# A change to a kernel

A Trainium2 kernel in raw Bass. Each change is traced through the code before it is run; then its result is given, and at the end why.

## The inputs

From the reference program:

~~~python
D_MODEL = 1024
BATCH = 1
SEQ = 256
DEPTH = 2
CHUNK = 64
Q_BLOCK = 128
ROPE_THETA = 500000.0
NORM_EPS = 1e-6
NEG_INF = -1e30
N_EVEN = (DEPTH + 1) // 2
N_ODD = DEPTH // 2
H_A = 8
Q_LORA = 256
KV_LORA = 128
NOPE_A = 64
ROPE_A = 32
V_A = 64
H_B = 8
DH_B = 64
ROT_B = DH_B // 4
H_IDX = 8
D_IDX = 32
ROT_IDX = D_IDX // 4
TOPK_MAX = 256
EVEN_SPLIT_SIZES = (Q_LORA, KV_LORA, ROPE_A, H_B * DH_B, H_B * DH_B, H_B * DH_B, H_IDX * D_IDX, D_IDX, H_IDX)
IN_EVEN = sum(EVEN_SPLIT_SIZES)
MIX_EVEN = H_A * V_A + H_B * DH_B
H_C = 8
DH_C = 64
ROT_C = DH_C // 4
IN_ODD = 3 * H_C * 2 * DH_C
MIX_ODD = H_C * 2 * DH_C
D_FF = 2816
N_EXP = 8
TOP_E = 2
D_FF_E = 3584
kernel_name = 'hybrid_mla_dsa_diffattn_moe_streaming'
_drawn_inputs = setup_inputs
def setup_inputs(seed: int = 0) -> dict:
    key = jax.random.key(seed)
    keys = jax.random.split(key, 32)
    kl = [keys[i] for i in range(32)]
    f32 = jnp.float32
    def w(i, shape, fan_in):
        return jax.random.normal(kl[i], shape, f32) * fan_in ** -0.5
    def gain(i, shape):
        return 1.0 + 0.02 * jax.random.normal(kl[i], shape, f32)
    E, O = N_EVEN, N_ODD
    return {
        'x': jax.random.normal(kl[0], (BATCH, SEQ, D_MODEL), f32),
        'ev_norm_mix': gain(1, (E, D_MODEL)),
        'ev_w_in': w(2, (E, D_MODEL, IN_EVEN), D_MODEL),
        'ev_g_q_lat': gain(3, (E, Q_LORA)),
        'ev_w_uq': w(4, (E, Q_LORA, H_A * (NOPE_A + ROPE_A)), Q_LORA),
        'ev_g_kv_lat': gain(5, (E, KV_LORA)),
        'ev_w_ukv': w(6, (E, KV_LORA, H_A * (NOPE_A + V_A)), KV_LORA),
        'ev_g_idx_k': gain(7, (E, D_IDX)),
        'ev_w_out': w(8, (E, MIX_EVEN, D_MODEL), MIX_EVEN),
        'ev_norm_ffn': gain(9, (E, D_MODEL)),
        'ev_w_gate': w(10, (E, D_MODEL, D_FF), D_MODEL),
        'ev_w_up': w(11, (E, D_MODEL, D_FF), D_MODEL),
        'ev_w_down': w(12, (E, D_FF, D_MODEL), D_FF),
        'od_norm_mix': gain(13, (O, D_MODEL)),
        'od_w_qkv': w(14, (O, D_MODEL, IN_ODD), D_MODEL),
        'od_lambda_q1': 0.1 * jax.random.normal(kl[15], (O, DH_C), f32),
        'od_lambda_k1': 0.1 * jax.random.normal(kl[16], (O, DH_C), f32),
        'od_lambda_q2': 0.1 * jax.random.normal(kl[17], (O, DH_C), f32),
        'od_lambda_k2': 0.1 * jax.random.normal(kl[18], (O, DH_C), f32),
        'od_g_sub': gain(19, (O, 2 * DH_C)),
        'od_w_out': w(20, (O, MIX_ODD, D_MODEL), MIX_ODD),
        'od_norm_ffn': gain(21, (O, D_MODEL)),
        'od_w_router': w(22, (O, D_MODEL, N_EXP), D_MODEL),
        'od_w_gate_e': w(23, (O, N_EXP, D_MODEL, D_FF_E), D_MODEL),
        'od_w_up_e': w(24, (O, N_EXP, D_MODEL, D_FF_E), D_MODEL),
        'od_w_down_e': w(25, (O, N_EXP, D_FF_E, D_MODEL), D_FF_E),
        'final_norm': gain(26, (D_MODEL,)),
    }
def setup_inputs(seed=0):
    import zlib
    import numpy as np
    out = dict(_drawn_inputs(seed))
    spreads = {}
    factors = {'ev_g_q_lat': 3.838,
     'od_norm_mix': 2.691,
     'final_norm': 22.131,
     'od_lambda_k1': 3.233,
     'od_lambda_k2': 5.143,
     'od_g_sub': 3.308,
     'od_norm_ffn': 3.071}
    for name, (base, spread) in spreads.items():
        noise = np.random.default_rng([zlib.crc32(name.encode()), seed]).standard_normal(out[name].shape)
        drawn = base * np.exp(spread * noise) if base else spread * noise
        out[name] = __import__('jax').numpy.asarray(drawn.astype(out[name].dtype))
    for name, factor in factors.items():
        out[name] = (out[name] * factor).astype(out[name].dtype)
    return out
~~~

## The kernel

This version passes the check below. Parts that the changes do not touch are left out, as marked.

~~~python
import math
from contextlib import ExitStack
import concourse.bass as bass
from concourse import mybir
ALU = mybir.AluOpType
ACT = mybir.ActivationFunctionType
AX = mybir.AxisListType
F32 = mybir.dt.float32
F32R = mybir.dt.float32r
I32 = mybir.dt.int32
U32 = mybir.dt.uint32
P = 128
S, D = 256, 1024
T = S // P
KC = D // P
# ... lines 16 to 24 left out
D_FF, D_FF_E, N_EXP = 2816, 3584, 8
IN_EVEN = 2248
C_Q, C_KV, K_ROPE, Q_B, K_B, V_B, Q_I, K_I, W_I = 0, 256, 384, 416, 928, 1440, 1952, 2208, 2240
# ... lines 28 to 30 left out
IN_COLS = [(C_Q, Q_B), (Q_I, IN_EVEN), (Q_B, K_B), (K_B, V_B), (V_B, Q_I)]
LAMBDA_INIT = 0.8 - 0.6 * math.exp(-0.3)
RAW, HL = 7, 3
TW = 2048
# ... lines 35 to 37 left out
FFN_STEPS = 6
# ... lines 39 to 41 left out
AHEAD = 3
E_STEPS = D_FF_E // 512
JOB = 6 * E_STEPS
MAX_OVER = 3
COLS = N_EXP + MAX_OVER + 1
SLOTS = COLS * P
FILL_FFN, FILL_QKV, FILL_MOE = 8, 24, 40
QKV_COLS = [0, 1024, 2048, 512, 1536, 2560]
# ... lines 50 to 52 left out
G_MIX0, G_QL, G_KV, G_FFN0, G_MIX1, G_SUB, G_FFN1, N_GAINS = 0, 8, 10, 11, 19, 27, 28, 36
K_ID, K_IOTA, K_TRI, K_HID, K_E, N_CONST = 0, 128, 256, 384, 768, 776
# ... lines 55 to 73 left out
def trunk(nc, a):
    x_in, consts_in, rope_in, out = a["x"], a["consts"], a["rope"], a["out"]
    with ExitStack() as ctx:
        base = 16512
        limit = 229368
        def at(name, offset, shape, dt=F32):
            return nc.alloc_sbuf_tensor_at(name, shape, dt, offset=offset).ap()
        top = [base]
        def sb(name, shape, dt=F32):
            size = 4
            for n in shape[1:]:
                size *= n
            o = top[0]
            top[0] = (o + size + 31) // 32 * 32
            assert top[0] <= limit, (name, top[0])
            return at(name, o, shape, dt), o
        def sem(name):
            return ctx.enter_context(nc.semaphore(name))
        raw, _ = sb("raw", [P, RAW, TW])
        w_hi, _ = sb("w_hi", [P, HL, TW], F32R)
        w_lo, _ = sb("w_lo", [P, HL, TW], F32R)
        x, _ = sb("x_sb", [P, T, D])
        xt_hi, xt_at = sb("xt_hi", [P, KC, S], F32R)
        xt_lo, _ = sb("xt_lo", [P, KC, S], F32R)
        z, z_at = sb("z", [P, T, ZW])
# ... lines 99 to 105 stand in the diff
        cst, _ = sb("cst", [P, N_CONST])
        rope, _ = sb("rope_sb", [P, T, N_ROT])
        key_mask, _ = sb("key_mask", [P, T, S])
        gains, _ = sb("gains", [P, N_GAINS])
        stat, _ = sb("stat", [P, 96])
        sums, _ = sb("sums", [P, 64])
        peak, _ = sb("peak", [P, 4, 2])
        recip, _ = sb("recip", [P, 8])
        top8, _ = sb("top8", [P, 8])
        over, _ = sb("over", [P, 5], I32)
        rows, _ = sb("rows", [P, 2 * T], U32)
        x_rows = nc.dram_tensor("x_rows", [SLOTS, D], F32, kind="Internal").ap()
        xn = at("xn", z_at + 16384, [P, T, D])
# ... lines 119 to 122 left out
        qb_t = at("qb_t", xt_at + 4096, [P, 4, S])
        kb_t = at("kb_t", xt_at + 12288, [P, 4, S])
        ob_hi = at("ob_hi", qk_at, [P, 4, S], F32R)
        ob_lo = at("ob_lo", qk_at + 4096, [P, 4, S], F32R)
        rope_tmp = at("rope_tmp", ka_at + 2048, [P, 2, 2 * T * H * DH // 8])
        oc_hi = at("oc_hi", qa_at, [P, 4, S], F32R)
        oc_lo = at("oc_lo", qa_at + 4096, [P, 4, S], F32R)
        last_hi = at("last_hi", z_at + 16384, [P, 2, S], F32R)
        last_lo = at("last_lo", z_at + 18432, [P, 2, S], F32R)
# ... lines 132 to 144 stand in the diff
        sel_t = at("sel_t", qa_at + 9216, [P, S], F32R)
        ident_r = at("ident_r", qa_at + 10240, [P, P], F32R)
        place = at("place", qa_at + 10752, [P, T, COLS])
        gate = at("gate", qa_at + 10752 + 96, [P, T, COLS])
        place_now = at("place_now", qa_at + 10944, [P, T])
# ... lines 150 to 156 stand in the diff
        wr_lo = at("wr_lo", pr_at + 4608, [P, KC, N_EXP], F32R)
        final_gain = at("final_gain", pr_at, [P, D])
# ... lines 159 to 170 stand in the diff
        cst_landed = sem("cst_landed")
        mix_landed = sem("mix_landed")
        small_landed = sem("small_landed")
        raw_landed = [sem(f"raw_landed{i}") for i in range(RAW)]
# ... lines 175 to 177 left out
        ones_set = sem("ones_set")
# ... lines 179 to 183 left out
        src_ready = sem("src_ready")
        fill_t = sem("fill_t")
        fill_hi = sem("fill_hi")
        fill_lo = sem("fill_lo")
        inv_ready = sem("inv_ready")
# ... lines 189 to 200 left out
        x_added = sem("x_added")
# ... lines 202 to 204 left out
        v_step = sem("v_step")
# ... lines 206 to 226 left out
        f_thi = sem("f_thi")
        f_tlo = sem("f_tlo")
        f_add = sem("f_add")
        xn_split = sem("xn_split")
# ... lines 231 to 240 stand in the diff
        routed = sem("routed")
        m_silu = sem("m_silu")
        m_h = sem("m_h")
        m_t = sem("m_t")
        m_thi = sem("m_thi")
        m_tlo = sem("m_tlo")
        sel_ready = sem("sel_ready")
        gathered = sem("gathered")
        xg_hi_ready = sem("xg_hi_ready")
        xg_lo_ready = sem("xg_lo_ready")
# ... lines 251 to 259 left out
        gain_row_landed = sem("gain_row_landed")
        rows_scaled = sem("rows_scaled")
# ... lines 262 to 272 left out
        def pre_tiles():
            t = []
            def in_tile(q, half):
                c0, c1 = IN_COLS[q]
# ... lines 277 to 313 left out
        def _(sp):
# ... lines 315 to 356 left out
        def _(act):
# ... lines 358 to 365 left out
            def job_hi(j, i):
                g = T_MOE + i
                act.wait_ge(raw_landed[g % RAW], j * (16 * JOB // RAW) + 16 * (g // RAW + 1))
                act.wait_ge(tile_used, j * JOB + g - HL + 1)
                act.activation(w_hi[:, g % HL, :], raw[:, g % RAW, :], ACT.Copy).then_inc(hi_ready, 1)
# ... lines 371 to 405 left out
            def fill_block(b, gain):
                for k in range(2):
                    filled[1] += 1
                    act.wait_ge(fill_t, filled[1])
                    for c in range(4 * k, 4 * k + 4):
                        act.activation(xt_hi[:, c, b * P:b * P + P], B[block_bank(b, k)][:, (c % 4) * P:(c % 4 + 1) * P], ACT.Copy,
                                       scale=gains[:, gain(c):gain(c) + 1]).then_inc(fill_hi, 1)
            def fill_o(layer, half, b):
                dst = (xt_hi, ob_hi, oc_hi, ob_hi)[2 * layer + half]
                act.wait_ge(o_t, 4 * layer + 2 * half + b + 1)
                act.activation(dst[:, 0:4, b * P:b * P + P], B[o_bank(half, b)].rearrange("p (c t) -> p c t", c=4), ACT.Copy,
                               scale=gains[:, G_SUB:G_SUB + 1] if layer else 1.0).then_inc(o_filled_hi, 1)
# ... lines 418 to 429 left out
            for k in range(2):
                act.wait_ge(lat_t, k + 1)
                for c in range(2 * k, min(2 * k + 2, 3)):
                    act.activation(lat_hi[:, c, :], B[4 + k][:, (c % 2) * S:(c % 2 + 1) * S], ACT.Copy,
                                   scale=gains[:, G_QL + c:G_QL + c + 1]).then_inc(lat_filled_hi, 1)
# ... lines 435 to 542 left out
            def head_squares(g):
                b, half = g % 2, g // 2
                act.wait_ge(o_out, 4 + g + 1)
                for h in range(4):
# ... lines 547 to 549 left out
                    act.activation(z[:, b, D:D + 2 * DH], o, ACT.Square, scale=(2 * DH) ** -0.5,
                                   accum_out=stat[:, HEAD_MS + 4 * g + h:HEAD_MS + 4 * g + h + 1]).then_inc(o_squares, 1)
            act.wait_ge(lam_dots, 2)
            act.activation(stat[:, LAM:LAM + 2], stat[:, LAM:LAM + 2], ACT.Exp).then_inc(lam_exp, 1)
            attend_even(beside_even)
            fill_o(0, 1, 0)
            hi_part(T_FFN)
            fill_o(0, 1, 1)
            fill_block(0, lambda c: G_FFN0 + c)
# ... lines 559 to 564 stand in the diff
            act.wait_ge(inv_ready, 3)
            for n in range(FFN_STEPS + 1):
                g, u, d = ffn_tiles(n)
                w = 512 if n < FFN_STEPS - 1 else 256
# ... lines 569 to 571 left out
                if g:
                    act.wait_ge(tile_used, T_FFN + g[-1] + 1)
                    for b in range(T):
                        if n:
                            act.wait_ge(f_h, 2 * n)
                        act.activation(sg[:, b, 0:w], B[b][:, 0:w], ACT.Silu, scale=stat[:, 2 + b:3 + b]).then_inc(f_silu, 1)
# ... lines 578 to 580 left out
                if d:
                    c = 4 if n < FFN_STEPS else 2
                    for b in range(T):
                        act.wait_ge(f_t, 2 * (n - 1) + b + 1)
                        dst, bank = (ht_hi, B[4]) if n < FFN_STEPS else (last_hi, B[4 - b])
                        act.activation(dst[:, 0:c, b * P:b * P + P], bank[:, 0:c * P].rearrange("p (c t) -> p c t", c=c),
                                       ACT.Copy).then_inc(f_thi, 1)
# ... lines 588 to 599 left out
            act.wait_ge(inv_ready, 4)
# ... lines 601 to 629 left out
            def beside_second(i):
# ... lines 631 to 636 left out
                    hi_part(T_OUT1 + 2)
                elif i == 6:
                    fill_o(1, 0, 1)
                elif i == 8:
# ... lines 641 to 646 stand in the diff
            hi_part(T_OUT1 + 3)
# ... lines 648 to 673 stand in the diff
                    act.wait_ge(gathered, j * 2 + 2 + k + 1)
                    act.activation(xg_hi[:, 4 * k:4 * k + 4, :], B[1 + 2 * k].rearrange("p (c t) -> p c t", c=4), ACT.Copy)\
                       .then_inc(xg_hi_ready, 1)
# ... lines 677 to 683 stand in the diff
                    g, u, d = job_tiles(n)
                    for i in g + u:
                        if i >= AHEAD:
                            job_hi(j, i)
# ... lines 688 to 704 left out
                for i in range(AHEAD):
                    if i:
                        act.wait_ge(tile_used, j * JOB + T_MOE + JOB - 2 + i)
                        act.activation(y_hi[:, 512 * (i - 1):512 * i], B[4 + i][:, :], ACT.Copy).then_inc(y_hi_ready, 1)
                    job_hi(j + 1, i)
                take_turned(j + 1)
            act.wait_ge(routed, 1)
# ... lines 712 to 714 left out
            act.wait_ge(added, n_over * 4 + 4 * N_EXP + 1)
# ... lines 716 to 718 left out
        def _(pool):
# ... lines 720 to 725 left out
            pool.dma_start(g_idx, a["ev_g_idx_k"].to_broadcast([P, D_IDX])).then_inc(small_landed, 16)
            for k, name in enumerate(("od_lambda_q1", "od_lambda_k1", "od_lambda_q2", "od_lambda_k2")):
                pool.dma_start(lam_in[:, k], a[name].to_broadcast([P, DH])).then_inc(small_landed, 16)
            pool.memset(ones[:, :], 1.0).then_inc(ones_set, 1)
# ... lines 730 to 734 left out
            def rotate(qk, n):
# ... lines 736 to 747 left out
                pool.tensor_tensor(x2, x2, t1, ALU.add).then_inc(qk_roped, 1)
            rotate(z[:, :, Q_B:V_B].rearrange("p b (n d) -> p b n d", n=2 * H), 2 * H)
            pool.wait_ge(x_added, 1)
# ... lines 751 to 754 left out
            def rotate_unit(k):
                c0 = QKV_COLS[k]
# ... lines 757 to 760 left out
            for n in range(2 * H):
                u, nk = 4 * H + n, P * (n // 4 % 2 + 1)
                pool.wait_ge(coef_ready, n + 1)
                p_0, p_1 = pr[:, u % 3, 0:nk], pr[:, u % 3, S:S + nk]
                pool.tensor_scalar(p_1, p_1, stat[:, COEF + n:COEF + n + 1], None, ALU.mult).then_inc(weighed, 1)
                pool.wait_ge(weighed, n + 1)
                pool.tensor_tensor(p_0, p_0, p_1, ALU.add).then_inc(mixed, 1)
                if n == 6:
                    rotate_unit(3)
                elif n == 7:
                    rotate_unit(4)
            pool.wait_ge(o_out, 8)
# ... lines 773 to 784 stand in the diff
            for b in range(T):
                for k in range(2):
                    pool.indirect_dma_start(x_rows, bass.IndirectOffsetOnAxis(ap=rows[:, 2 * b + k:2 * b + k + 1], axis=0), xn[:, b], None)\
                        .then_inc(rows_sent, 16)
        @block.vector
        def _(dve):
            steps = [0]
            def link(ins):
                steps[0] += 1
                ins.then_inc(v_step, 1)
                dve.wait_ge(v_step, steps[0])
            def lo_part(i):
                size = size_of[i]
                dve.wait_ge(hi_ready, i + 1)
                dve.tensor_tensor(w_lo[:, i % HL, 0:size], raw[:, i % RAW, 0:size], w_hi[:, i % HL, 0:size].bitcast(F32),
                                  ALU.subtract).then_inc(lo_ready, 1)
            def job_lo(j, i):
                g = T_MOE + i
                dve.wait_ge(hi_ready, j * JOB + g + 1)
                dve.tensor_tensor(w_lo[:, g % HL, :], raw[:, g % RAW, :], w_hi[:, g % HL, :].bitcast(F32), ALU.subtract)\
                   .then_inc(lo_ready, 1)
            counts = {"squares": 0, "root": 0, "chunks": 0, "inverse": 0}
            def inverse_root(c0, n, squared, scale=1.0):
                counts["squares"] += squared
                dve.wait_ge(squares, counts["squares"])
                dve.tensor_scalar(stat[:, c0:c0 + n], stat[:, c0:c0 + n], scale, EPS, ALU.mult, ALU.add).then_inc(var_ready, 1)
                counts["root"] += 1
                dve.wait_ge(root_ready, counts["root"])
# ... lines 813 to 822 stand in the diff
                    counts["chunks"] += len(mine)
                    dve.wait_ge(fill_hi, counts["chunks"])
                    for c in mine:
                        scale = 1.0 if gain is None else gains[:, gain(c):gain(c) + 1]
                        dve.scalar_tensor_tensor(xt_lo[:, c, :], B[4 + g][:, (c % 2) * S:(c % 2 + 1) * S], scale,
                                                 xt_hi[:, c, :].bitcast(F32), ALU.mult, ALU.subtract).then_inc(fill_lo, 1)
            def qkv_unit(k):
                c0 = QKV_COLS[k]
# ... lines 831 to 833 left out
            def in_unit(q):
                c0, c1 = IN_COLS[q]
# ... lines 836 to 838 left out
            def fill_block(b, gain):
                for k in range(2):
                    counts["chunks"] += 4
                    dve.wait_ge(fill_hi, counts["chunks"])
                    for c in range(4 * k, 4 * k + 4):
                        dve.scalar_tensor_tensor(xt_lo[:, c, b * P:b * P + P], B[block_bank(b, k)][:, (c % 4) * P:(c % 4 + 1) * P],
                                                 gains[:, gain(c):gain(c) + 1], xt_hi[:, c, b * P:b * P + P].bitcast(F32),
                                                 ALU.mult, ALU.subtract).then_inc(fill_lo, 1)
            def fill_o(layer, half, b):
                hi, dst = ((xt_hi, xt_lo), (ob_hi, ob_lo), (oc_hi, oc_lo), (ob_hi, ob_lo))[2 * layer + half]
                hi, dst = hi[:, 0:4, b * P:b * P + P].bitcast(F32), dst[:, 0:4, b * P:b * P + P]
                src = B[o_bank(half, b)].rearrange("p (c t) -> p c t", c=4)
                dve.wait_ge(o_filled_hi, 4 * layer + 2 * half + b + 1)
                if layer:
                    dve.scalar_tensor_tensor(dst, src, gains[:, G_SUB:G_SUB + 1], hi, ALU.mult, ALU.subtract).then_inc(o_filled_lo, 1)
                else:
                    dve.tensor_tensor(dst, src, hi, ALU.subtract).then_inc(o_filled_lo, 1)
            def add_out(layer, b):
                for q in range(2):
# ... lines 858 to 861 left out
                    part = x[:, b, 512 * q:512 * q + 512]
                    dve.tensor_tensor(part, B[2 * q + b][:, :], part, ALU.add).then_inc(x_added, 1)
            def rotate(v, n, f, col):
# ... lines 865 to 869 left out
                tmp = (sc[:, 2, 0:size], sc[:, 2, S:S + size]) if size <= S else (sc[:, 0, 0:size], sc[:, 1, 0:size])
# ... lines 871 to 961 left out
            def leave_even(g):
                dst = o_a[:, g] if g < 2 else z[:, g - 2, Q_B:K_B]
# ... lines 964 to 1020 left out
            def add_down(n, tiles):
                for half in range(2):
                    dve.wait_ge(tile_used, T_FFN + tiles[min(half, len(tiles) - 1)] + 1)
                    for b in range(T):
# ... lines 1025 to 1027 left out
                        part = x[:, b, 512 * half:512 * half + 512]
# ... lines 1029 to 1068 left out
            def add_last(b):
                for half in range(2):
# ... lines 1071 to 1075 left out
                    part = x[:, b, 512 * half:512 * half + 512]
# ... lines 1077 to 1117 left out
            def head_norm(g0, n):
# ... lines 1119 to 1122 left out
                dve.tensor_tensor(mean, mean, recip[:, 0:4 * n], ALU.add).then_inc(var_ready, 1)
                counts["root"] += 1
                dve.wait_ge(root_ready, counts["root"])
                dve.reciprocal(mean, mean).then_inc(inv_ready, 1)
                counts["inverse"] += 1
                dve.wait_ge(inv_ready, counts["inverse"])
# ... lines 1129 to 1163 left out
                elif i == 9:
                    head_norm(2, 1)
            attend_odd(1, beside_second)
            fill_o(1, 1, 0)
# ... lines 1168 to 1183 stand in the diff
            def take_next(j):
                for k in range(2):
# ... lines 1186 to 1199 stand in the diff
            def pair(c):
                return small(c).rearrange("p (b e) -> p b e", b=T)
            lg, top, gap, pick = pair(0), pair(16), small(32, 2), small(40, 4).rearrange("p (b k) -> p b k", b=T)
            chose, mix, tmp, spot, pick_0 = pair(48), pair(64), pair(80), pair(96), pair(184)
# ... lines 1204 to 1237 stand in the diff
            for b in range(T):
# ... lines 1239 to 1262 stand in the diff
            dve.tensor_scalar(first_row, iota_e, float(P), -1.0, ALU.mult, ALU.add)
            link(dve.tensor_tensor(moved, rank, iota_e, ALU.subtract))
            link(dve.tensor_scalar(moved, moved, float(P), float((N_EXP - 2) * P), ALU.mult, ALU.add))
            for b in range(T):
                dve.scalar_tensor_tensor(moved_of[:, b], spot[:, b], float(P), moved, ALU.is_gt, ALU.mult)
                link(dve.tensor_tensor(row_of[:, b], spot[:, b], first_row, ALU.add))
            link(dve.tensor_tensor(row_of, row_of, moved_of, ALU.add))
            for b in range(T):
                for k, one in enumerate((pick_0, tmp)):
# ... lines 1272 to 1278 stand in the diff
                for n in range(E_STEPS + 1):
                    g, u, d = job_tiles(n)
                    for i in g + u:
                        if i >= AHEAD:
                            job_lo(j, i)
                    if n == E_STEPS:
                        job_lo(j, d[0])
                    if d:
                        dve.wait_ge(m_thi, j * E_STEPS + n)
                        dve.tensor_tensor(ht_lo[:, :, turned(n - 1)], B[4].rearrange("p (c t) -> p c t", c=4),
                                          ht_hi[:, :, turned(n - 1)].bitcast(F32), ALU.subtract).then_inc(m_tlo, 1)
# ... lines 1290 to 1305 left out
                for k in range(2):
                    dve.wait_ge(y_hi_ready, j * 2 + k + 1)
                    dve.tensor_tensor(y_lo[:, 512 * k:512 * k + 512], B[5 + k][:, :],
                                      y_hi[:, 512 * k:512 * k + 512].bitcast(F32), ALU.subtract).then_inc(y_lo_ready, 1)
                    if k == 0:
                        job_lo(j + 1, 0)
                for k in range(4):
                    b, half = k % 2, k // 2
                    part = x[:, b, 512 * half:512 * half + 512]
# ... lines 1315 to 1331 left out
        def _(pe):
            def three(out_ap, l_hi, l_lo, r_hi, r_lo, first, last):
                pe.matmul(out_ap, l_hi, r_hi, start=first, stop=False)
                pe.matmul(out_ap, l_hi, r_lo, start=False, stop=False)
                return pe.matmul(out_ap, l_lo, r_hi, start=False, stop=last)
# ... lines 1337 to 1677 left out
            def turn_heads(first, half, qk):
                c0 = D * qk + 512 * half
# ... lines 1680 to 1763 left out
            all_of(out_half(1, 1, 0, 1))
            fill_o(1, 1, 1)
            all_of(out_half(1, 1, 1, 0))
# ... lines 1767 to 1799 stand in the diff
                    for c in range(4 * half, 4 * half + 4):
                        m = pe.transpose(B[1 + 2 * half][:, (c % 4) * P:(c % 4 + 1) * P], xg_tok[:, c * P:c * P + P], ident)
                    m.then_inc(gathered, 1)
            def turn_sel(j):
                pe.wait_ge(sel_ready, j + 1)
# ... lines 1805 to 1814 stand in the diff
                def products(tiles, bank):
                    for k, i in enumerate(tiles):
                        g = T_MOE + i
                        pe.wait_ge(hi_ready, j * JOB + g + 1)
                        for c in range(4):
                            kc = 4 * k + c
                            with_hi(B[bank][:, :], xg_hi[:, kc, :], xg_lo[:, kc, :], hi_of(g, c, 512), kc == 0)
# ... lines 1822 to 1835 left out
                pe.wait_ge(xg_lo_ready, j + 1)
# ... lines 1837 to 1865 left out
                for k in range(4):
                    b, half = k % 2, k // 2
                    pe.wait_ge(y_lo_ready, j * 2 + half + 1)
                    for part in (y_hi, y_lo):
                        m = pe.matmul(B[SCATTER_BANKS[k]][:, :], sel_t[:, b * P:b * P + P], part[:, 512 * half:512 * half + 512],
                                      start=(part is y_hi), stop=(part is y_lo))
# ... lines 1872 to 1877 stand in the diff
    return nc
SCATTER_BANKS = [7, 4, 5, 6]
def turn_bank(g):
# ... lines 1881 to 1924 left out
~~~

## The check

Each version is built for the chip and then run in the instruction-level simulator with its race detector on. The run must end, and the outputs must be finite and agree with the reference within bounds. A version can fail by a data race, a semaphore race, a deadlock, NaN or inf, wrong values, a read of memory that it has not written, or a refusal by the build. The simulator fills memory that was never written with NaN and refuses most reads of bytes that still belong to an earlier tile. The race detector takes semaphore waits and drains, with what follows from them, as order. Queue order serves between TensorE's matmuls and transposes, except in the row-tile case below; on another engine it does not order a compute instruction's write after an earlier compute instruction's read, whatever the distance. It also counts as data races, when nothing orders them, two engines on one PSUM bank and 32-partition quadrant, reads included; two matmuls from different row tiles of one tiling mode into one bank and quadrant; and two Pool instructions in which different Q7 cores both read or both write the same 16 partitions, the cores being counted from each operand's start partition. A wait on an engine's compute instruction covers its earlier compute instructions. Most reads of SBUF or PSUM bytes last written under another tensor's name are refused, padding included.

## Change 1, to the kernel above

~~~diff
--- before.py
+++ after.py
@@ -99,7 +99,7 @@
         qa, qa_at = sb("qa", [P, T, H, NOPE + ROPE_A])
         ka, ka_at = sb("ka", [P, T, H, NOPE + ROPE_A])
         qk_t, qk_at = sb("qk_t", [P, 2, KC, S])
-        idx_t, _ = sb("idx_t", [P, 3, S])
+        idx_t, idx_at = sb("idx_t", [P, 3, S])
         sc, sc_at = sb("sc", [P, 3, 512])
         pr, pr_at = sb("pr", [P, 3, 512])
         pt, _ = sb("pt", [P, 2, 2, P])
@@ -132,13 +132,13 @@
         ht_hi = at("ht_hi", z_at + 8192, [P, 4, S], F32R)
         ht_lo = at("ht_lo", z_at + 12288, [P, 4, S], F32R)
         o_a = at("o_a", qa_at, [P, T, 512])
-        xn_hi = at("xn_hi", qk_at, [P, T, D], F32R)
-        xn_lo = at("xn_lo", qk_at + 8192, [P, T, D], F32R)
+        xn_hi = at("xn_hi", qk_at + 8192, [P, T, D], F32R)
+        xn_lo = at("xn_lo", qk_at, [P, T, D], F32R)
         xg_hi = at("xg_hi", xt_at, [P, KC, P], F32R)
         xg_lo = at("xg_lo", xt_at + 4096, [P, KC, P], F32R)
         xg_tok = at("xg_tok", xt_at + 8192, [P, D])
         zeros = at("zeros", qa_at, [P, D])
-        gain_row = at("gain_row", qa_at + 4096, [P, D])
+        gain_row = at("gain_row", idx_at, [P, D])
         y_hi = at("y_hi", qa_at, [P, D], F32R)
         y_lo = at("y_lo", qa_at + 4096, [P, D], F32R)
         sel = at("sel", qa_at + 8192, [P, T, P], F32R)
@@ -150,7 +150,6 @@
         gate_now = at("gate_now", qa_at + 10976, [P, T])
         moe_s = at("moe_s", pr_at + 4928, [P, 240])
         top_i = at("top_i", pr_at + 4864, [P, T, 8], U32)
-        logit_rows = at("logit_rows", sc_at, [N_EXP, S])
         over_s = at("over_s", sc_at + 1024, [P, 144])
         wr = at("wr", pr_at + 4096, [P, KC, N_EXP])
         wr_hi = at("wr_hi", pr_at + 4352, [P, KC, N_EXP], F32R)
@@ -159,12 +158,16 @@
         g_idx = at("g_idx", pr_at + 4096, [P, D_IDX])
         lam_in = at("lam_in", pr_at + 4096 + 128, [P, 4, DH])
         gain_rows = at("gain_rows", pr_at, [N_GAINS, P])
-        junk = at("junk", sc_at, [P, D])
+        junk = at("junk", sc_at + 2048, [P, D])
         ident = cst[:, K_ID:K_ID + P]
         iota = cst[:, K_IOTA:K_IOTA + P]
         tri = cst[:, K_TRI:K_TRI + P]
         iota_e = cst[:, K_E:K_E + 8]
         ones, _ = sb("ones", [P, P])
+        ones_r, _ = sb("ones_r", [P, P], F32R)
+        tri_r, _ = sb("tri_r", [P, P], F32R)
+        iota_1, _ = sb("iota_1", [P, P])
+        chose_r, _ = sb("chose_r", [P, T, 8], F32R)
         hidden = [cst[:, K_HID:K_HID + P], cst[:, K_HID + P:K_HID + P + S]]
         B = [nc.alloc_psum_tensor(f"bank{i}", [P, 512], F32).ap() for i in range(8)]
         x_landed = sem("x_landed")
@@ -231,10 +234,12 @@
         xn_split_lo = sem("xn_split_lo")
         wr_split = sem("wr_split")
         wr_split_lo = sem("wr_split_lo")
-        logits_t = sem("logits_t")
-        logits_out = sem("logits_out")
         logits = sem("logits")
         chosen = sem("chosen")
+        iota_ready = sem("iota_ready")
+        counted = sem("counted")
+        hi_gathered = sem("hi_gathered")
+        rows_gained = sem("rows_gained")
         gate_exp = sem("gate_exp")
         places = sem("places")
         place_copied = sem("place_copied")
@@ -559,6 +564,9 @@
             hi_part(T_FFN + 1)
             fill_block(1, lambda c: G_FFN0 + c)
             hi_part(T_FFN + 2)
+            act.wait_ge(ones_set, 1)
+            act.activation(ones_r, ones, ACT.Copy).then_inc(wr_split, 1)
+            act.activation(tri_r, tri, ACT.Copy).then_inc(wr_split, 1)
             act.wait_ge(x_added, 4)
             token_squares(2)
             root(2, 2)
@@ -641,6 +649,7 @@
                     head_squares(2)
                     root(HEAD_MS + 8, 4)
             attend_odd(1, beside_second)
+            act.activation(ident_r, ident, ACT.Copy).then_inc(wr_split, 1)
             fill_o(1, 1, 0)
             head_squares(3)
             root(HEAD_MS + 12, 4)
@@ -648,26 +657,27 @@
             fill_o(1, 1, 1)
             act.wait_ge(late_landed, 32)
             act.activation(wr_hi[:, :, :], wr[:, :, :], ACT.Copy).then_inc(wr_split, 1)
+            job_hi(0, 0)
             fill_block(0, lambda c: G_FFN1 + c)
+            job_hi(0, 1)
             fill_block(1, lambda c: G_FFN1 + c)
             act.wait_ge(x_added, 8)
             token_squares(6)
             root(6, 2)
+            act.wait_ge(inv_ready, 8)
             for b in range(T):
-                act.wait_ge(src_ready, b + 1)
-                act.activation(xn_hi[:, b], xn[:, b], ACT.Copy).then_inc(xn_split, 1)
-            act.activation(ident_r, ident, ACT.Copy).then_inc(wr_split, 1)
-            for i in range(AHEAD):
-                job_hi(0, i)
-            act.wait_ge(chosen, 1)
+                act.wait_ge(rows_gained, b + 1)
+                act.activation(xn_hi[:, b], xn[:, b], ACT.Copy, scale=stat[:, 6 + b:7 + b]).then_inc(xn_split, 1)
+            job_hi(0, 2)
+            for k in range(2):
+                act.wait_ge(hi_gathered, k + 1)
+                act.activation(xg_hi[:, 4 * k:4 * k + 4, :], B[1 + 2 * k].rearrange("p (c t) -> p c t", c=4), ACT.Copy)\
+                   .then_inc(xg_hi_ready, 1)
+            for b in range(T):
+                act.wait_ge(xn_split_lo, b + 1)
+                act.activation(xn[:, b], xn[:, b], ACT.Copy, scale=stat[:, 6 + b:7 + b]).then_inc(rows_scaled, 1)
+            act.wait_ge(chosen, 2)
             act.activation(moe_s[:, 32:34], moe_s[:, 32:34], ACT.Exp).then_inc(gate_exp, 1)
-            def take_first():
-                for k in range(2):
-                    act.wait_ge(gathered, k + 1)
-                    for c in range(4 * k, 4 * k + 4):
-                        e = act.activation(xg_hi[:, c, :], B[1 + 2 * k][:, (c % 4) * P:(c % 4 + 1) * P], ACT.Copy,
-                                           scale=gains[:, G_FFN1 + c:G_FFN1 + c + 1])
-                    e.then_inc(xg_hi_ready, 1)
             def take_next(j):
                 act.wait_ge(tile_used, j * JOB + T_MOE + job_tiles(E_STEPS - 1)[1][-1] + 1)
                 for k in range(2):
@@ -677,7 +687,6 @@
             def take_turned(j):
                 act.wait_ge(sel_turned, j + 1)
                 act.activation(sel_t[:, :], B[7][:, 0:S], ACT.Copy).then_inc(sel_t_ready, 1)
-            take_first()
             take_turned(0)
             def job(j):
                 for n in range(E_STEPS + 1):
@@ -773,12 +782,7 @@
             pool.dma_start(wr[:, :, :], a["od_w_router"][0].rearrange("(c p) e -> p c e", p=P)).then_inc(late_landed, 16)
             pool.dma_start(final_gain[:, :], a["final_norm"].rearrange("(o d) -> o d", o=1).to_broadcast([P, D]))\
                 .then_inc(late_landed, 16)
-            pool.wait_ge(x_added, 5)
             pool.dma_start(gain_row, a["od_norm_ffn"].to_broadcast([P, D])).then_inc(gain_row_landed, 16)
-            pool.wait_ge(gain_row_landed, 16)
-            pool.wait_ge(xn_split_lo, 2)
-            for b in range(T):
-                pool.tensor_tensor(xn[:, b], xn[:, b], gain_row, ALU.mult).then_inc(rows_scaled, 1)
             pool.wait_ge(rows_scaled, T)
             pool.wait_ge(rows_known, 1)
             pool.wait_ge(rows_cleared, 16 * COLS)
@@ -813,10 +817,6 @@
                 dve.reciprocal(stat[:, c0:c0 + n], stat[:, c0:c0 + n]).then_inc(inv_ready, 1)
                 counts["inverse"] += 1
                 dve.wait_ge(inv_ready, counts["inverse"])
-            def norm_tokens(c0):
-                inverse_root(c0, 2, 2)
-                for b in range(T):
-                    dve.tensor_scalar(xn[:, b], x[:, b], stat[:, c0 + b:c0 + b + 1], None, ALU.mult).then_inc(src_ready, 1)
             def fill(gain, banks=4, chunks=8):
                 for g in range(banks):
                     mine = [c for c in (2 * g, 2 * g + 1) if c < chunks]
@@ -1168,16 +1168,23 @@
             head_norm(3, 1)
             lo_part(T_OUT1 + 3)
             fill_o(1, 1, 1)
-            dve.wait_ge(wr_split, 1)
+            dve.tensor_scalar(iota_1, iota, 1.0, None, ALU.add).then_inc(iota_ready, 1)
+            dve.wait_ge(wr_split, 4)
             dve.tensor_tensor(wr_lo[:, :, :], wr[:, :, :], wr_hi[:, :, :].bitcast(F32), ALU.subtract).then_inc(wr_split_lo, 1)
             add_out(1, 0)
+            job_lo(0, 0)
+            dve.wait_ge(gain_row_landed, 16)
+            def gain_rows_of(b):
+                dve.wait_ge(x_added, 6 + 2 * b)
+                dve.tensor_tensor(xn[:, b], x[:, b], gain_row, ALU.mult).then_inc(rows_gained, 1)
+            gain_rows_of(0)
             fill_block(0, lambda c: G_FFN1 + c)
             add_out(1, 1)
+            gain_rows_of(1)
             fill_block(1, lambda c: G_FFN1 + c)
-            norm_tokens(6)
             def select(j):
                 dve.tensor_copy(place_now[:, :], place[:, :, bass.ds(j, 1)].rearrange("p b o -> p (b o)")).then_inc(place_copied, 1)
-                dve.wait_ge(place_copied, j + 1)
+                dve.wait_ge(place_copied, j)
                 for b in range(T):
                     e = dve.tensor_scalar(sel[:, b, :], iota, place_now[:, b:b + 1], None, ALU.is_equal)
                 e.then_inc(sel_ready, 1)
@@ -1186,14 +1193,6 @@
                     dve.wait_ge(xg_hi_ready, j * 2 + 2 + k + 1)
                     e = dve.tensor_tensor(xg_lo[:, 4 * k:4 * k + 4, :], B[1 + 2 * k].rearrange("p (c t) -> p c t", c=4),
                                           xg_hi[:, 4 * k:4 * k + 4, :].bitcast(F32), ALU.subtract)
-                e.then_inc(xg_lo_ready, 1)
-            def take_first():
-                for k in range(2):
-                    dve.wait_ge(xg_hi_ready, k + 1)
-                    for c in range(4 * k, 4 * k + 4):
-                        e = dve.scalar_tensor_tensor(xg_lo[:, c, :], B[1 + 2 * k][:, (c % 4) * P:(c % 4 + 1) * P],
-                                                     gains[:, G_FFN1 + c:G_FFN1 + c + 1], xg_hi[:, c, :].bitcast(F32),
-                                                     ALU.mult, ALU.subtract)
                 e.then_inc(xg_lo_ready, 1)
             def small(c, n=16):
                 return moe_s[:, c:c + n]
@@ -1204,34 +1203,56 @@
             cnt, ov, cum, rank, number = (small(c, 8) for c in (112, 120, 128, 136, 168))
             this, over_e = (over_s[:, c:c + 24].rearrange("p (o e) -> p o e", o=MAX_OVER) for c in (0, 24))
             over_place, over_gate = (over_s[:, c:c + 48].rearrange("p (b o e) -> p b o e", b=T, o=MAX_OVER) for c in (48, 96))
-            dve.wait_ge(logits_t, 1)
-            dve.tensor_copy(logit_rows, B[0][0:N_EXP, 0:S]).then_inc(logits_out, 1)
-            dve.wait_ge(logits, 1)
-            link(dve.tensor_copy(lg, B[6][:, 0:16].rearrange("p (b e) -> p b e", b=T)))
-            for b in range(T):
+            def two_best(b):
+                dve.wait_ge(logits, b + 1)
+                link(dve.tensor_copy(lg[:, b], B[b][:, 0:8]))
                 link(dve.max(top[:, b], lg[:, b]))
                 link(dve.max_index(top_i[:, b], top[:, b], lg[:, b]))
-            dve.tensor_copy(pick, top_i[:, :, 0:2])
+                link(dve.tensor_copy(pick[:, b], top_i[:, b, 0:2]))
+                dve.tensor_scalar(pick_0[:, b], iota_e, pick[:, b, 0:1], None, ALU.is_equal)
+                link(dve.tensor_scalar(tmp[:, b], iota_e, pick[:, b, 1:2], None, ALU.is_equal))
+                dve.tensor_tensor(chose_r[:, b], pick_0[:, b], tmp[:, b], ALU.add).then_inc(chosen, 1)
+            two_best(0)
+            inverse_root(6, 2, 2)
+            job_lo(0, 1)
+            two_best(1)
             link(dve.tensor_tensor(gap, top[:, :, 1], top[:, :, 0], ALU.subtract))
             link(dve.tensor_tensor(gap, gap, stat[:, 6:8], ALU.mult))
+            chose = chose_r[:, :, :].bitcast(F32)
+            dve.wait_ge(iota_ready, 1)
+            dve.wait_ge(places, 1)
             for b in range(T):
-                dve.tensor_scalar(pick_0[:, b], iota_e, pick[:, b, 0:1], None, ALU.is_equal)
-                link(dve.tensor_scalar(tmp[:, b], iota_e, pick[:, b, 1:2], None, ALU.is_equal))
-            dve.tensor_tensor(chose, pick_0, tmp, ALU.add).then_inc(chosen, 1)
+                link(dve.scalar_tensor_tensor(spot[:, b, 0:1], B[6 + b][:, 0:1], 1.0, chose[:, b, 0:1], ALU.add, ALU.mult))
+            for b in range(T):
+                one = dve.tensor_scalar(sel[:, b, :], iota_1, spot[:, b, 0:1], None, ALU.is_equal)
+            one.then_inc(sel_ready, 1)
             for b in range(T):
                 dve.wait_ge(xn_split, b + 1)
-                dve.tensor_tensor(xn_lo[:, b], xn[:, b], xn_hi[:, b].bitcast(F32), ALU.subtract).then_inc(xn_split_lo, 1)
-            dve.wait_ge(places, 1)
+                dve.scalar_tensor_tensor(xn_lo[:, b], xn[:, b], stat[:, 6 + b:7 + b], xn_hi[:, b].bitcast(F32),
+                                         ALU.mult, ALU.subtract).then_inc(xn_split_lo, 1)
+            dve.wait_ge(counted, 1)
+            link(dve.tensor_copy(cnt, B[5][:, 0:8]))
             for b in range(T):
-                link(dve.tensor_scalar(spot[:, b], B[7][:, 8 * b:8 * b + 8], 1.0, None, ALU.add))
-            link(dve.tensor_copy(cnt, B[7][:, 16:24]))
-            link(dve.tensor_tensor(spot, spot, chose, ALU.mult))
+                link(dve.scalar_tensor_tensor(spot[:, b], B[6 + b][:, 0:8], 1.0, chose[:, b], ALU.add, ALU.mult))
+            link(dve.tensor_scalar(ov, cnt, float(P), None, ALU.is_gt))
+            link(dve.tensor_tensor_scan(cum, ones[:, 0:8], ov, 0.0, ALU.mult, ALU.add))
+            link(dve.tensor_tensor(rank, cum, ov, ALU.mult))
+            link(dve.memset(number, 0.0))
+            dve.tensor_copy(number[:, 0:1], cum[:, 7:8])
+            for o in range(MAX_OVER):
+                one = dve.tensor_scalar(this[:, o], rank, float(o + 1), None, ALU.is_equal)
+            link(one)
+            link(dve.tensor_tensor(over_e, this, iota_e.unsqueeze(1).to_broadcast([P, MAX_OVER, 8]), ALU.mult))
+            link(dve.tensor_reduce(number[:, 1:1 + MAX_OVER], over_e, AX.X, ALU.add))
+            dve.tensor_copy(over[:, :], number[:, 0:5]).then_inc(routed, 1)
+            for k in range(2):
+                dve.wait_ge(gathered, k + 1)
+                one = dve.tensor_copy(xg_lo[:, 4 * k:4 * k + 4, :], B[2 * k].rearrange("p (c t) -> p c t", c=4))
+            one.then_inc(xg_lo_ready, 1)
+            job_lo(0, 2)
             link(dve.memset(place[:, :, :], -1.0))
             link(dve.memset(gate[:, :, :], 0.0))
             link(dve.tensor_scalar(place[:, :, 0:8], spot, -1.0, None, ALU.add))
-            select(0)
-            for i in range(AHEAD):
-                job_lo(0, i)
             dve.wait_ge(gate_exp, 1)
             link(dve.tensor_scalar(small(34, 2), gap, 1.0, None, ALU.add))
             link(dve.reciprocal(small(36, 2), small(34, 2)))
@@ -1239,24 +1260,13 @@
                 link(dve.scalar_tensor_tensor(mix[:, b], tmp[:, b], moe_s[:, 32 + b:33 + b], pick_0[:, b], ALU.mult, ALU.add))
                 link(dve.tensor_scalar(mix[:, b], mix[:, b], moe_s[:, 36 + b:37 + b], None, ALU.mult))
             dve.tensor_copy(gate[:, :, 0:8], mix)
-            take_first()
-            link(dve.tensor_scalar(ov, cnt, float(P), None, ALU.is_gt))
-            link(dve.tensor_tensor_scan(cum, ones[:, 0:8], ov, 0.0, ALU.mult, ALU.add))
-            link(dve.tensor_tensor(rank, cum, ov, ALU.mult))
-            link(dve.memset(number, 0.0))
-            dve.tensor_copy(number[:, 0:1], cum[:, 7:8])
-            for o in range(MAX_OVER):
-                e = dve.tensor_scalar(this[:, o], rank, float(o + 1), None, ALU.is_equal)
-            link(e)
             for b in range(T):
                 dve.tensor_tensor(over_place[:, b], this, spot[:, b].unsqueeze(1).to_broadcast([P, MAX_OVER, 8]), ALU.mult)
-                dve.tensor_tensor(over_gate[:, b], this, mix[:, b].unsqueeze(1).to_broadcast([P, MAX_OVER, 8]), ALU.mult)
-            link(dve.tensor_tensor(over_e, this, iota_e.unsqueeze(1).to_broadcast([P, MAX_OVER, 8]), ALU.mult))
+                one = dve.tensor_tensor(over_gate[:, b], this, mix[:, b].unsqueeze(1).to_broadcast([P, MAX_OVER, 8]), ALU.mult)
+            link(one)
             dve.tensor_reduce(place[:, :, N_EXP:N_EXP + MAX_OVER], over_place, AX.X, ALU.add)
-            dve.tensor_reduce(gate[:, :, N_EXP:N_EXP + MAX_OVER], over_gate, AX.X, ALU.add)
-            link(dve.tensor_reduce(number[:, 1:1 + MAX_OVER], over_e, AX.X, ALU.add))
+            link(dve.tensor_reduce(gate[:, :, N_EXP:N_EXP + MAX_OVER], over_gate, AX.X, ALU.add))
             link(dve.tensor_scalar(place[:, :, N_EXP:N_EXP + MAX_OVER], place[:, :, N_EXP:N_EXP + MAX_OVER], -1.0 - P, None, ALU.add))
-            dve.tensor_copy(over[:, :], number[:, 0:5]).then_inc(routed, 1)
             first_row, moved = small(144, 8), small(152, 8)
             row_of, moved_of = pair(200), over_s[:, 0:16].rearrange("p (b e) -> p b e", b=T)
             row_at = small(216, 2 * T)
@@ -1272,7 +1282,6 @@
                     link(dve.tensor_tensor_reduce(moved_of[:, b], one[:, b], row_of[:, b], 1.0, 0.0, ALU.mult, ALU.add,
                                                   row_at[:, 2 * b + k:2 * b + k + 1]))
             dve.tensor_copy(rows[:, :], row_at).then_inc(rows_known, 1)
-            dve.wait_ge(rows_scaled, T)
             dve.wait_ge(routed, 1)
             dve.engine_nop().then_inc(added, 1)
             def job(j):
@@ -1767,33 +1776,32 @@
             pe.wait_ge(x_added, 6)
             fill_block(0)
             all_of(out_half(1, 1, 1, 1))
+            def router(b):
+                if b == 0:
+                    pe.wait_ge(wr_split_lo, 1)
+                for c in range(KC):
+                    pe.wait_ge(fill_lo, FILL_MOE + KC * b + c + 1)
+                    x_hi, x_lo = xt_hi[:, c, b * P:b * P + P], xt_lo[:, c, b * P:b * P + P]
+                    m = three(B[b][:, 0:N_EXP], x_hi, x_lo, wr_hi[:, c, :], wr_lo[:, c, :], c == 0, c == KC - 1)
+                m.then_inc(logits, 1)
+            router(0)
             pe.wait_ge(x_added, 8)
             fill_block(1)
-            pe.wait_ge(wr_split_lo, 1)
-            for c in range(KC):
-                pe.wait_ge(fill_lo, FILL_MOE + KC + c + 1)
-                m = three(B[0][0:N_EXP, 0:S], wr_hi[:, c, :], wr_lo[:, c, :], xt_hi[:, c, :], xt_lo[:, c, :], c == 0, c == KC - 1)
-            m.then_inc(logits_t, 1)
-            pe.wait_ge(logits_out, 1)
-            for b in range(T):
-                m = pe.transpose(B[6][:, 8 * b:8 * b + 8], logit_rows[:, b * P:b * P + P], ident[0:N_EXP, 0:N_EXP])
-            m.then_inc(logits, 1)
+            router(1)
+            pe.wait_ge(wr_split, 4)
             pe.wait_ge(chosen, 1)
-            pe.wait_ge(ones_set, 1)
-            m0, m1 = moe_s[:, 48:56], moe_s[:, 56:64]
-            pe.matmul(B[7][:, 0:8], tri, m0, start=True, stop=True)
-            pe.matmul(B[7][:, 8:16], tri, m1, start=True, stop=False)
-            pe.matmul(B[7][:, 8:16], ones[:, :], m0, start=False, stop=True)
-            pe.matmul(B[7][:, 16:24], ones[:, :], m0, start=True, stop=False)
-            pe.matmul(B[7][:, 16:24], ones[:, :], m1, start=False, stop=True).then_inc(places, 1)
-            def gather_first(half):
-                if half == 0:
-                    pe.wait_ge(sel_ready, 1)
+            pe.matmul(B[6][:, 0:8], tri_r, chose_r[:, 0], start=True, stop=True)
+            pe.matmul(B[7][:, 0:8], ones_r, chose_r[:, 0], start=True, stop=False)
+            pe.matmul(B[5][:, 0:8], ones_r, chose_r[:, 0], start=True, stop=False)
+            pe.wait_ge(chosen, 2)
+            pe.matmul(B[7][:, 0:8], tri_r, chose_r[:, 1], start=False, stop=True).then_inc(places, 1)
+            pe.matmul(B[5][:, 0:8], ones_r, chose_r[:, 1], start=False, stop=True).then_inc(counted, 1)
+            def gather_first(part, half):
                 for c in range(4 * half, 4 * half + 4):
-                    dst = B[1 + 2 * (c // 4)][:, (c % 4) * P:(c % 4 + 1) * P]
-                    for k, (b, part) in enumerate([(b, part) for b in range(T) for part in (xn_hi, xn_lo)]):
-                        m = pe.matmul(dst, part[:, b, c * P:c * P + P], sel[:, b, :], start=(k == 0), stop=(k == 3))
-                m.then_inc(gathered, 1)
+                    dst = B[(1 if part is xn_hi else 0) + 2 * half][:, (c % 4) * P:(c % 4 + 1) * P]
+                    for b in range(T):
+                        m = pe.matmul(dst, part[:, b, c * P:c * P + P], sel[:, b, :], start=(b == 0), stop=(b == 1))
+                m.then_inc(hi_gathered if part is xn_hi else gathered, 1)
             def turn_next(j):
                 pe.wait_ge(x_rows_landed, j * 16 + 16)
                 for half in range(2):
@@ -1805,10 +1813,13 @@
                 for b in range(T):
                     m = pe.matmul(B[7][:, b * P:b * P + P], sel[:, b, :], ident_r[:, :], start=True, stop=True)
                 m.then_inc(sel_turned, 1)
+            pe.wait_ge(sel_ready, 1)
+            pe.wait_ge(xn_split, 2)
+            for half in range(2):
+                gather_first(xn_hi, half)
             pe.wait_ge(xn_split_lo, 2)
-            gather_first(0)
-            gather_first(1)
-            pe.wait_ge(wr_split, 2)
+            for half in range(2):
+                gather_first(xn_lo, half)
             pe.wait_ge(routed, 1)
             turn_sel(0)
             def job(j):
@@ -1872,6 +1883,7 @@
                     m.then_inc(scattered, 1)
                 pe.wait_ge(added, j * 4 + 2)
                 turn_sel(j + 1)
+            pe.wait_ge(xg_hi_ready, 2)
             n_over = pe.value_load(over[0:1, 0:1], min_val=0, max_val=MAX_OVER)
             with pe.Fori(0, n_over + N_EXP) as j:
                 job(j)
~~~

### Trace

1. Hunks in order.
- `idx_at` is named. `xn_hi` and `xn_lo` swap halves of `qk_t`. `gain_row` moves to `idx_at`, `junk` to `sc_at + 2048`, and `logit_rows` goes.
- New tensors are `ones_r`, `tri_r`, `iota_1`, `chose_r`. New semaphores are `iota_ready`, `counted`, `hi_gathered`, `rows_gained`.
- ACT makes `ones_r` and `tri_r` during the first FFN, `ident_r` after attention, and runs `job_hi(0, 0..2)` interleaved. It scales xn into `xn_hi`, copies banks 1 and 3 to `xg_hi`, and scales xn in place.
- Pool loses the gain multiply. DVE loses `norm_tokens` and gains `gain_rows_of`, `two_best`, the early `sel` and a reordered tail.
- PE routes per block into B[0] and B[1], counts in B[5..7], gathers hi into B[1], B[3] and lo into B[0], B[2], and adds a wait on `xg_hi_ready`.

2. Space. The new bytes are 3*512 + 64 = 1600. Visible sizes: raw 57344, w 49152, x and xt 24576, z 24576 (if ZW is 3072, which fits xn ending at 24576), qa and ka 12288, qk_t 16384, idx 3072, sc 6144, pr 6144, pt 2048, cst 3104, key_mask 2048, the small ones 960, ones 512. With base 16512 that is 224864, and 226464 with the new ones. 2904 bytes remain for `rope_sb`, which takes 8 bytes per N_ROT, rounded up to 32, so N_ROT may reach 360. N_ROT is left out, but rotary widths 32, 16 and 8 make it much smaller.

3. Does `gain_row` collide? It is 4096 bytes: all 3072 of idx_t and sc bytes 0..1024. `over_s` starts at sc 1024 and `junk` spans sc 2048..6144, exactly to the end of sc. So `token_squares(6)` does not touch it. The DMA is issued after `pool.wait_ge(o_out, 8)`, behind layer 1's attention; idx_t is layer 0's. DVE's rotations that use sc precede the outputs. Whether a left-out line uses sc row 0 later cannot be seen; the shown ones do not.

4. Does the moved `junk` hit rotate's `sc[:, 2]`? The printed full-width token squares follow `x_added` waits, and the rotations that use sc follow the inverse root that consumes the first token squares. A narrow 256-wide square would land in sc row 1 only, where row 0 was before. Its call is left out.

5. `wr_split`. ACT increments it in order: ones_r 1, tri_r 2, ident_r 3, wr_hi 4. DVE and PE wait for 4, so every copy is covered. ACT reads `ones` after `act.wait_ge(ones_set, 1)`, and that wait also orders DVE's scan read of `ones`, through wr_split.
`ident_r` at qa_at+10240 is ka_at+4096, just past rope_tmp's end (ka_at+2048+2048). Above oc_lo's end at 8192 too. No printed write strikes it.

6. Early `xn`. xn[:, 0] starts at z_at+16384, which is z[:, 1, D]: the very scratch `head_squares(3)` writes. DVE has passed `head_norm(3, 1)`, which waits for ACT's root, so that write is over. DVE's `fill_o(1, 1, 1)` waited for `o_filled_hi`, hence for the turns by PE. `gain_rows_of(b)` waits for `x_added` 6 and 8, its own adds, and for `gain_row_landed` 16. Ordered.

7. Deadlock around the jobs' first tiles.
- `job_hi(0, 0)` needs tile_used T_MOE-2, a tile of half 0 of the output projection, before fill_block(0).
- `job_hi(0, 1)` needs T_MOE-1. PE reaches that in `out_half(1, 1, 1, 0)`, before turning block 0; it does not need ACT's later work.
- `job_hi(0, 2)` needs T_MOE, which PE reaches in `out_half(1, 1, 1, 1)`, after turning block 0 and before router(0).
- DVE's `job_lo(0, 0)` sits before fill_block(0), and ACT has issued its hi half earlier. `job_lo(0, 1)` and `job_lo(0, 2)` likewise follow. No circle.

8. Router banks. Router(0) writes B[0] after PE's `x_added` 6, so add_out(1, 0) has read it. Router(1) writes B[1] after `x_added` 8. `block_bank` is left out. While fill_block(0) runs, B[3] is still to be written and B[1] is unread, so they are unlikely banks; whether it could be B[0] cannot be settled. Banks 4 to 7 would match `fill`, which reads `B[4 + g]`.
Router(1)'s last wait is fill_lo 40+8+8 = 56, so all fill readers are past before B[5], B[6], B[7] are written.

9. Counting. B[6] = tri·c0; B[7] = ones·c0 + tri·c1; B[5] = ones·(c0+c1). Each bank holds one group, so the Trainium skill's page on PSUM, where a starting matmul clears the bank's written-bits, gives no interference between them. 0/1 values are exact in F32R. `places` rises on B[7]'s last matmul; B[6] was issued earlier on PE, whose matmuls complete in order. B[5] has its own `counted`, and is another bank than those DVE reads then.

10. The first `sel`. spot = (rank + 1)·chose, compared to iota + 1: an unchosen token gives 0 and matches none of 1..128. For rank 0, spot 1 matches column 0. For rank 127, 128 matches column 127. `iota_1` is guarded by `iota_ready`. The later full write of spot over column 0 is a write after read on DVE; `link(dve.tensor_copy(cnt, ...))` stands between and its wait covers the sel instructions.

11. `two_best`. The unlinked pick_0 write precedes the linked tmp write, so the sum sees both. The ACT Exp waits `chosen` 2, but gap is computed after that increment: is it stale? Before it ACT has waited `xn_split_lo` 2, and DVE issues those splits after both linked gap instructions. Ordered.

12. ACT's `inv_ready` 8. The printed waits give 3 for the first FFN and 4 for layer 1. `recip[:, 0:4 * n]` with 8 columns suits one head_norm for groups 0 and 1, then (2, 1) and (3, 1): 5, 6, 7. `inverse_root(6, 2, 2)` is 8. Its first call is in left-out lines, but this count agrees.

13. xn's split. ACT reads xn for xn_hi, DVE reads it and raises `xn_split_lo`, ACT then writes xn in place: the wait orders it behind both reads. Pool's DMA waits `rows_scaled` 2 from ACT. xn_lo over ob_hi and ob_lo is written after PE's last output product. Values: x·gain·inverse root, the same product as before.

14. Gathers. The hi gather writes B[1] and B[3] after `chosen` 2, behind DVE's reading of B[1]. The lo gather writes B[0] and B[2] while ACT reads 1 and 3: separate banks. Each column part closes its pair before the next start. `xg_hi` and `xg_lo` overwrite xt_hi only after the routers. `gathered` ends at 2 and `xg_hi_ready` at 2, as job waits of j*2+2+k+1 need. In the job PE waits `xg_lo_ready`, which no longer implies xg_hi; `pe.wait_ge(xg_hi_ready, 2)` before the loop supplies it.

15. `select`. Its first call is now for 1: place_copied becomes 1, the wait asks 1; at 11 it asks 11. sel_ready is 1 from the early sel, then 2. Consistent.
Removed `rows_scaled` wait on DVE: it protected gain_row under y_lo at qa_at+4096; gain_row has left that place.
turn_sel(0) overwrites B[7] after `routed`, which follows DVE's spot reads. The moved_of overwrite of `this` follows `link(one)`.

16. Weighing. No printed line yields a fault. The riskiest new access is PE's use of first `xg_hi`, closed by `pe.wait_ge(xg_hi_ready, 2)`; next is the Exp of gap, closed by the wait on `xn_split_lo`. What remains open is block_bank against B[0], the sc use in left-out lines, and the inverse count. The expectation is that the version passes.

Verdict before the run: it passes the check (chance of passing: 80 in 100).

### Result

The version passed the check. It also gave the right result on a Trainium2 chip.

## Why change 1 passed

A near version failed with a data race:

~~~text
PsumBankConflict: PSUM bank conflict (core 0): PE WRITE(bank7) and the earlier DVE READ(bank7) both use PSUM bank 7, partitions 0-31, and nothing orders them: the earlier instruction is DVE instruction #523 and engine PE is only synchronized with DVE instructions through #520.
[cut]
~~~

From that version to this one:

~~~diff
--- before.py
+++ after.py
@@ -818,8 +818,4 @@
                 counts["inverse"] += 1
                 dve.wait_ge(inv_ready, counts["inverse"])
-            def norm_tokens(c0):
-                inverse_root(c0, 2, 2)
-                for b in range(T):
-                    dve.tensor_scalar(xn[:, b], x[:, b], stat[:, c0 + b:c0 + b + 1], None, ALU.mult).then_inc(src_ready, 1)
             def fill(gain, banks=4, chunks=8):
                 for g in range(banks):
@@ -1189,5 +1185,5 @@
             def select(j):
                 dve.tensor_copy(place_now[:, :], place[:, :, bass.ds(j, 1)].rearrange("p b o -> p (b o)")).then_inc(place_copied, 1)
-                dve.wait_ge(place_copied, j + 1)
+                dve.wait_ge(place_copied, j)
                 for b in range(T):
                     e = dve.tensor_scalar(sel[:, b, :], iota, place_now[:, b:b + 1], None, ALU.is_equal)
@@ -1825,4 +1821,5 @@
             for half in range(2):
                 gather_first(xn_lo, half)
+            pe.wait_ge(routed, 1)
             turn_sel(0)
             def job(j):
@@ -1888,5 +1885,4 @@
                 turn_sel(j + 1)
             pe.wait_ge(xg_hi_ready, 2)
-            pe.wait_ge(routed, 1)
             n_over = pe.value_load(over[0:1, 0:1], min_val=0, max_val=MAX_OVER)
             with pe.Fori(0, n_over + N_EXP) as j:
~~~

The easiest place to break is PE's reuse of bank 7. `B[7]` holds the ranks of block 1. DVE reads column 0 early for `sel`, then reads all eight columns in `link(dve.scalar_tensor_tensor(spot[:, b], B[6 + b][:, 0:8], 1.0, chose[:, b], ALU.add, ALU.mult))`. `turn_sel(0)` then writes the transposed `sel` into `B[7]`.

Its own wait, `sel_ready` 1, covers only the early read, and `xn_split_lo` 2 covers only DVE's splits. Three DVE instructions follow the second split: the `cnt` copy, the spot for `B[6]`, and the spot for `B[7]`. The near version took `routed` only after `turn_sel(0)`. Its message has DVE's bank 7 read at #523 and PE synchronized through #520, so #520 is likely the second split and #523 the second spot.

The passing version has `pe.wait_ge(routed, 1)` in front of `turn_sel(0)`. `routed` is raised by the copy into `over`, which DVE issues after both spot reads, and a wait on a compute instruction covers its engine's earlier compute instructions. The same wait still precedes `value_load`.

The rule comes from the check and the message: two engines on one bank and quadrant must be ordered. The PSUM page of the Trainium skill calls such an overlap a hardware error.

The trace in hindsight. The forecast was right. Step 15 decided it: "turn_sel(0) overwrites B[7] after `routed`, which follows DVE's spot reads". The space sum recounts to 224864, 226464 and 2904 bytes left, and the last fill wait to 56.

Step 16 ranked `xg_hi` and the Exp above this access, although bank 7 is the one the near run shows breaking. Step 8 on `block_bank`, step 3 on later uses of sc, step 7 on which product releases each tile, and step 12 on the count of 8 rested on left-out lines. The pass settles for the simulator that none of them races or hangs, and the separate chip run gave the right result.

To carry over. When early work on PE is moved ahead of another engine's reads, check for each PSUM bank it rewrites that a wait before the write covers the last read of that bank, and not just an earlier read of one column.
